# A change to a kernel

A Trainium2 kernel in raw Bass. Each change is traced through the code before it is run; then its result is given, and at the end why.

## The inputs

From the reference program:

~~~python
D_MODEL = 1024
BATCH = 1
SEQ = 128
DEPTH = 2
DEC_BATCH = 1
DEC_SEQ = 1024
PAST_LEN = 128
GRID_W = 64
N_MIXERS = 3
N_SC = len(range(0, DEPTH, N_MIXERS))
N_MLA = len(range(1, DEPTH, N_MIXERS))
N_HY = len(range(2, DEPTH, N_MIXERS))
D_FF = 4 * D_MODEL
MOD_CHUNKS = 6
EPS = 1e-6
N_HEADS = 16
QK_NOPE = 64
ROPE_DIM = 32
AXIS_ROPE = ROPE_DIM // 2
QK_DIM = QK_NOPE + ROPE_DIM
V_DIM = 64
Q_RANK = 384
KV_RANK = 256
ROPE_THETA = 10000.0
Q_BLOCK = 128
HY_EMB = 33
HY_BANDS = (HY_EMB - 1) // 2
HY_ORDER = 64
HY_TARGET = 1e-2
HY_FAST = 0.3
HY_SLOW = 1.5
kernel_name = 'hybrid_conv_mla_hyena_diffusion_step'
F32 = jnp.float32
~~~

The reference program's inputs, by name, type and shape:

~~~text
x_prompt: float32 [1, 128, 1024]
x_sample: float32 [1, 1024, 1024]
cache_ckv: float32 [1, 1, 128, 256]
cache_kpe: float32 [1, 1, 128, 32]
c: float32 [1, 1024]
c_ctx: float32 [1024]
norm1_g: float32 [2, 1024]
norm2_g: float32 [2, 1024]
mod_w: float32 [2, 1024, 6144]
mod_b: float32 [2, 6144]
mlp_w1: float32 [2, 1024, 4096]
mlp_w2: float32 [2, 4096, 1024]
sc_w_in: float32 [1, 1024, 3072]
sc_conv_w: float32 [1, 3, 1024]
sc_conv_b: float32 [1, 1024]
sc_w_out: float32 [1, 1024, 1024]
mla_w_dq: float32 [1, 1024, 384]
mla_q_norm_g: float32 [1, 384]
mla_w_uq: float32 [1, 384, 1536]
mla_w_dkv: float32 [1, 1024, 288]
mla_kv_norm_g: float32 [1, 256]
mla_w_ukv: float32 [1, 256, 2048]
mla_qn_g: float32 [1, 96]
mla_kn_g: float32 [1, 96]
mla_w_o: float32 [1, 1024, 1024]
hy_w_in: float32 [0, 1024, 3072]
hy_conv_w: float32 [0, 3, 3072]
hy_conv_b: float32 [0, 3072]
hy_f_w0: float32 [0, 33, 64]
hy_f_b0: float32 [0, 64]
hy_f_w1: float32 [0, 64, 64]
hy_f_b1: float32 [0, 64]
hy_f_w2: float32 [0, 64, 64]
hy_f_b2: float32 [0, 64]
hy_f_w3: float32 [0, 64, 2048]
hy_sin_freq: float32 [0, 64]
hy_bias: float32 [0, 1024]
hy_w_out: float32 [0, 1024, 1024]
~~~

## The kernel

This version passes the check below. Parts that the changes do not touch are left out, as marked.

~~~python
from contextlib import ExitStack
import concourse.bass as bass
from concourse import mybir
from concourse.alu_op_type import AluOpType as ALU
ACT = mybir.ActivationFunctionType
AX_X = mybir.AxisListType.X
F32 = mybir.dt.float32
F32R = mybir.dt.float32r
ds = bass.ds
P = 128
D = 1024
KT = D // P
NS, NP = 1024, 128
N = NS + NP
NT = N // P
TB = 384
BANK = 512
FF = 4 * D
HT = 4
CHUNKS = FF // (HT * P)
MODS = 6 * KT
FIRST_MODS = 2 * KT
MOD_SLOTS = 8
EPS = 1e-6
HEADS, NOPE, ROPE, QK, VD = 16, 64, 32, 96, 64
QR, KVR = 384, 256
QT, CT = QR // P, KVR // P
# ... lines 28 to 34 left out
WSLOT = 1024
LAYERS = 2
# ... lines 37 to 46 left out
MLP_BLOCKS = CHUNKS * BLOCKS_CHUNK
# ... lines 48 to 50 left out
B_LAT = B_MLP0 + MLP_BLOCKS
B_ATT = B_LAT + QT + CT + 1
# ... lines 53 to 62 left out
def block_dmas(b):
    if B_ATT <= b <= B_WO:
        return 3 if (b - B_ATT) % 2 == 0 else 2
    return 1
def block_words(b):
    if B_ATT <= b < B_WO:
        return QT * 2 * QK + CT * 2 * NOPE if (b - B_ATT) % 2 == 0 else CT * 2 * VD
    return WSLOT
def raw_loaded(b):
    return 16 * sum(block_dmas(k) for k in range(b % 2, b + 1, 2))
def block_stages(b):
    if B_ATT <= b < B_WO:
        return 0
    for start in (B_MLP0, B_MLP1):
        if start <= b < start + MLP_BLOCKS:
            return 1 if (b - start) % BLOCKS_CHUNK < HT else 2
    return 1
NORM_STAGES = {B_IN: 1, B_MLP0: 1, B_LAT: 1, B_ATT: 2, B_MLP1: 1}
# ... lines 81 to 85 left out
def attention_released(b):
    p, odd = divmod(b - B_ATT, 2)
# ... lines 88 to 90 left out
class Place:
    def __init__(self, **at):
        self.at, self.step, self.i = dict(at), {}, None
    def enter(self, i, **step):
        self.i, self.step, self.entered = i, step, dict(self.at)
    def leave(self, turns):
        for k, n in self.step.items():
            assert self.at[k] - self.entered[k] == n, (k, self.at[k] - self.entered[k], n)
            self.at[k] = self.entered[k] + n * turns
        for k in self.at:
            assert k in self.step or self.at[k] == self.entered[k], k
        self.i, self.step = None, {}
    def count(self, key, back=0, f=lambda n: n):
        n = self.at[key] - back
        v = f(n)
        if self.i is None or not self.step.get(key):
            return v
        return self.i * (f(n + self.step[key]) - v) + v
def build(nc, T, outs):
    y_prompt, y_sample, new_ckv, new_kpe = outs
    with ExitStack() as ctx:
        def sem(name):
            return ctx.enter_context(nc.semaphore(name))
# ... lines 114 to 124 left out
        ones = new("ones", [P, P])
        trig = new("trig", [P, 2, NT, ROPE])
        eps = new("eps", [P, 1])
# ... lines 128 to 130 left out
        cond = new("cond", [P, KT, 2])
        cond_tmp = new("cond_tmp", [P, KT, 2])
        gain = new("gain", [P, 4, KT, 2])
        rstd = new("rstd", [P, N])
# ... lines 135 to 142 left out
        w_raw = [new(f"w_raw{s}", [P, WSLOT]) for s in range(2)]
        w_hi = [new(f"w_hi{s}", [P, WSLOT], F32R) for s in range(2)]
        w_lo = [new(f"w_lo{s}", [P, WSLOT], F32R) for s in range(2)]
        G0 = cursor[0]
        v32 = new("v32", [P, KT, N])
        hid_hi = at("hid_hi", [P, HT, N], F32R, G0)
        hid_lo = at("hid_lo", [P, HT, N], F32R, G0 + HT * N * 4)
        mod_first = at("mod_first", [P, MOD_SLOTS, WSLOT], F32, G0)
# ... lines 151 to 159 left out
        x_in = at("x_in", [P, NT, D], F32, H0)
        vec_in = at("vec_in", [P, 2, P], F32, H0 + NT * D * 4)
        y_out = at("y_out", [P, NT, D], F32, H0)
# ... lines 163 to 168 left out
        mod_raw = [new(f"mod_raw{s}", [P, WSLOT]) for s in range(2)]
        TW = N + 4
        tmp = [new(f"tmp{s}", [P, TW]) for s in range(4)]
# ... lines 172 to 183 left out
        for s in range(PR):
            p32.append(new(f"p32_{s}", [P, BANK]))
            p_lo.append(at(f"p_lo{s}", [P, BANK], F32R, cursor[0] - BANK * 4))
            p_hi.append(new(f"p_hi{s}", [P, BANK], F32R))
        sums = new("sums", [P, N])
# ... lines 189 to 193 left out
        ps = nc.alloc_psum_tensor("ps", [P, 8 * BANK], F32)
        def bank(k, n=BANK):
            return ps[:, k * BANK:k * BANK + n]
        def stage_ps(s):
            return ps[:, 3 * (s % 2) * BANK:3 * (s % 2 + 1) * BANK].rearrange("p (t n) -> p t n", t=3)[:, :, 0:TB]
        def parts(s, tile):
            v = stage_ps(s)
# ... lines 201 to 206 stand in the diff
            return k % 3 * BANK
        def pv_ps(g, rows_, n):
            return ps[rows_, (5 + g % 3) * BANK:(5 + g % 3) * BANK + n]
        SEGS = ((0, NS, 0), (NS, N, 1))
        w_loaded = [sem(f"w_loaded{s}") for s in range(2)]
        m_loaded = [sem(f"m_loaded{s}") for s in range(2)]
        mf_loaded = [sem(f"mf_loaded{s}") for s in range(MOD_SLOTS)]
        x_loaded = [sem(f"x_loaded{s}") for s in range(3)]
        w_hi_done = sem("w_hi_done")
# ... lines 216 to 221 stand in the diff
        gains_in = sem("gains_in")
        vec_loaded = sem("vec_loaded")
        turn_mm = sem("turn_mm")
        turn_out = sem("turn_out")
        cond_act = sem("cond_act")
        cond_ready = sem("cond_ready")
# ... lines 228 to 233 left out
        h_lo_done = sem("h_lo_done")
# ... lines 235 to 271 left out
        def _(sp):
            L = Place(b=0, m=FIRST_MODS)
            def load(*pieces):
                s = L.at["b"] % 2
                for piece in pieces:
                    sp.lower_ap_dma(piece[3])
                if L.i is not None or L.at["b"] >= 2:
                    sp.wait_ge(w_lo_done, L.count("b", 1))
                for off, kt, n, src in pieces:
                    dst = w_raw[s][:, off:off + kt * n].rearrange("p (k n) -> p k n", k=kt)
                    sp.dma_start(dst, src).then_inc(w_loaded[s], 16)
                L.at["b"] += 1
            def load_mod(l, col):
                s = L.at["m"] % 2
# ... lines 286 to 292 stand in the diff
            for name, src in (("norm1_g", T["norm1_g"].rearrange("l (m p) -> (l m) p", p=P)),
                              ("norm2_g", T["norm2_g"].rearrange("l (m p) -> (l m) p", p=P)),
                              ("conv_w", T["sc_conv_w"].rearrange("l w (m p) -> (l w m) p", p=P)),
                              ("conv_b", T["sc_conv_b"].rearrange("l (m p) -> (l m) p", p=P)),
# ... lines 297 to 301 left out
                sp.dma_start(vec_in[a:z, 1, :], src).then_inc(vec_loaded, 16)
            sp.dma_start(ident[:, :], T["ident"]).then_inc(const_in, 16)
            xs = T["x_sample"][0].rearrange("(t p) n -> p t n", p=P)
            for g in range(2):
                sp.dma_start(x_in[:, 4 * g:4 * g + 4, :], xs[:, 4 * g:4 * g + 4, :]).then_inc(x_loaded[g], 16)
            sp.dma_start(x_in[:, NS // P, :], T["x_prompt"][0]).then_inc(x_loaded[2], 16)
            for m in range(FIRST_MODS):
                if m >= MOD_SLOTS:
                    sp.wait_ge(mod_mm, m - MOD_SLOTS + 1)
                sp.dma_start(mod_first[:, m % MOD_SLOTS, :].rearrange("p (k n) -> p k n", k=KT),
                             mod_v[0][:, :, m * P:(m + 1) * P]).then_inc(mf_loaded[m % MOD_SLOTS], 16)
            sp.dma_start(trig[:, :, :, :], T["trig"]).then_inc(gains_in, 16)
            sp.dma_start(kpe[:, CACHE_K, :], T["cache_kpe"][0, 0]).then_inc(gains_in, 16)
            sp.dma_start(g_q[:, :], T["mla_qn_g"].to_broadcast([P, QK])).then_inc(gains_in, 16)
            sp.dma_start(g_k[:, :], T["mla_kn_g"].to_broadcast([P, QK])).then_inc(gains_in, 16)
            def load_in(f, m):
                for k, part in enumerate((1, 2, 0)):
                    load((0, KT, P, win_v[:, :, ds(f * P + part * D, P)]))
                    load_mod(0, m * P + k * P)
            load_in(0, FIRST_MODS)
            load_in(1, FIRST_MODS + 3)
            with sp.Fori(1, KT // 2) as i:
                L.enter(i - 1, b=6, m=6)
                for f in range(2):
                    load_in(i * 2 + f, i * 6 + (FIRST_MODS + 3 * f))
                L.leave(KT // 2 - 1)
            with sp.Fori(0, KT // 2) as i:
                L.enter(i, b=2, m=2)
# ... lines 330 to 332 left out
                L.leave(KT // 2)
            def load_mlp(l, mods):
                with sp.Fori(0, CHUNKS) as c:
                    L.enter(c, b=2 * HT, m=6 if mods else 0)
                    for k in range(2 * HT):
                        if k < HT:
                            load((0, KT, P, w1_v[l][:, :, ds(c * HT * P + k * P, P)]))
                        else:
                            load((0, HT, 2 * P, w2_v[l][:, ds(c * HT, HT), (k - HT) * 2 * P:(k - HT + 1) * 2 * P]))
                        if mods and k < 6:
                            load_mod(1, c * 6 * P + k * P)
                    L.leave(CHUNKS)
            load_mlp(0, True)
            if LAYERS > 1:
                for col in (0, P):
                    load((0, KT, P, dq_v[:, :, col:col + P]))
                sp.wait_ge(stage_done, stages_through(B_LAT - 1))
                sp.dma_start(cache_in[:, :], T["cache_ckv"][0, 0]).then_inc(cache_loaded, 16)
# ... lines 351 to 353 left out
                with sp.Fori(0, PAIRS) as p:
                    L.enter(p, b=2)
# ... lines 356 to 359 left out
                    L.leave(PAIRS)
                load(*[(a * P, z - a, P, wo_v[:, a:z, 0:P]) for a, z in ((0, 3), (3, 6), (6, KT))])
                load((0, KT, P, wo_v[:, :, P:2 * P]))
                sp.wait_ge(sums_used, 3 + 3 * PAIRS)
                sp.dma_start(x[:, :, :], x_dram).then_inc(x_back, 16)
                with sp.Fori(1, KT // 2) as i:
                    L.enter(i - 1, b=2)
                    for j in range(2):
                        load((0, KT, P, wo_v[:, :, ds(i * 2 * P + j * P, P)]))
                    L.leave(KT // 2 - 1)
                load_mlp(1, False)
            for t in range(NT):
                sp.wait_ge(turn_out, TURNS - 2 * NT + 2 * t + 2)
                dst = y_prompt[0] if t == NT - 1 else y_sample[0, t * P:(t + 1) * P, :]
                sp.dma_start(dst, y_out[:, t, :]).then_inc(y_stored, 16)
# ... lines 375 to 383 stand in the diff
                pool.wait_ge(w_hi_done, L.count("b", -1))
                pool.tensor_tensor(w_lo[s][:, 0:words], w_raw[s][:, 0:words], w_hi[s][:, 0:words].bitcast(F32),
                                   ALU.subtract).then_inc(w_lo_done, 1)
                L.at["b"] += 1
            def split_pairs(n):
                with pool.Fori(0, n) as i:
                    L.enter(i, b=2)
                    split_lo()
                    split_lo()
                    L.leave(n)
            def p_low(head, j):
                n = NP if j == STEPS - 1 else BANK
                s = (head * STEPS + j) % PR
                pool.wait_ge(p_hi_done, A.count("j", -1))
# ... lines 398 to 404 stand in the diff
                done = {}
                for part, value, signal in ((v_hi[:, :, VD:2 * VD], 1.0, p_free), (v_lo[:, :, VD:2 * VD], 0.0, p_free),
                                            (qT_lo[0][QK:QROWS, :], 0.0, p_free),
                                            (qT_lo[1][QK:QROWS, :], 0.0, arena_ready),
# ... lines 409 to 414 left out
                split_lo(block_words(B_ATT))
                split_lo(block_words(B_ATT + 1))
                split_lo(block_words(B_ATT))
                with pool.Fori(0, PAIRS - 1) as p:
                    L.enter(p, b=2)
                    A.enter(p, j=2 * STEPS)
                    for head in range(2):
                        for j in range(STEPS):
                            p_low(head, j)
                            if j == SPLIT_AT:
                                split_lo(block_words(B_ATT + 1) if head == 0 else WSLOT)
                    A.leave(PAIRS - 1)
                    L.leave(PAIRS - 1)
# ... lines 428 to 430 left out
                split_lo()
                split_pairs((B_END - B_WO - 2) // 2)
        @block.scalar
        def _(act):
            L = Place(b=0, s=2, hid=0)
            C = dict(sq=0, acc=0, t=0, h=0)
            A = Place(j=0, u=0, r=0, p=0)
            def split_hi(words=WSLOT):
# ... lines 439 to 441 left out
                if B_ATT <= b - 2 < B_WO:
                    act.wait_ge(unit_done, L.count("b", 2, attention_released))
                elif L.i is not None or b >= 2:
# ... lines 445 to 447 left out
            def rms(src, n, width):
                for j in range(n):
                    before = C["acc"] + (max(j - 2, 1) if j >= 2 else 0)
                    if before:
                        act.wait_ge(acc_done, before)
                    act.activation(tmp[j % 2][:, 0:N], src(j), ACT.Square, scale=width ** -0.5).then_inc(sq_done, 1)
                C["acc"] += n - 1
# ... lines 455 to 463 stand in the diff
                    for a, z, c in SEGS:
                        ins = act.activation(h_hi[:, j, a:z], tmp[j % 2][:, a:z], ACT.Identity,
                                             bias=mod[:, shift + j, c:c + 1])
                    ins.then_inc(h_hi_done, 1)
                    C["t"] += 1
# ... lines 469 to 471 left out
            def out_blocks(apart=False):
# ... lines 473 to 479 left out
                with act.Fori(0, n) as i:
                    L.enter(i, b=2, s=2)
                    two()
                    L.leave(n)
            def chunk(last=False):
                for k in range(2 * HT):
                    if not (last and k == 2 * HT - 1):
                        split_hi()
                    if k < HT:
                        act.wait_ge(stage_done, L.count("s", 1))
                        act.activation(cols3(tmp[0][:, 0:N]), stage_ps(L.at["s"]), ACT.Relu).then_inc(relu_done, 1)
                        L.at["s"] += 1
                        act.wait_ge(stage_free, L.count("s"))
                        act.activation(hid_hi[:, k, :], tmp[1][:, 0:N], ACT.Copy).then_inc(hid_hi_done, 1)
# ... lines 494 to 496 left out
            def mlp(last=False):
                n = CHUNKS - 1 if last else CHUNKS
                with act.Fori(0, n) as c:
                    L.enter(c, b=2 * HT, s=3 * HT, hid=HT)
                    chunk()
                    L.leave(n)
                if last:
                    chunk(True)
            act.wait_ge(turn_out, 2)
            for k, name in enumerate(("c", "c_ctx")):
                a, z = VEC[name]
# ... lines 508 to 515 stand in the diff
                    if k % 3 == 0:
                        act.wait_ge(stage_done, L.count("s", 1))
                        act.wait_ge(stage_free, L.count("s"))
                        act.activation(cols3(tmp[0][:, 0:N]), stage_ps(L.at["s"]), ACT.Copy).then_inc(stage_free, 1)
                    L.at["s"] += 1
            with act.Fori(0, KT // 2) as i:
                L.enter(i, b=6, s=6)
                in_blocks()
                L.leave(KT // 2)
            act.wait_ge(stage_free, L.at["s"])
            split_rows(v32)
            out_blocks()
            norm(0, 1)
            mlp(last=LAYERS == 1)
            if LAYERS > 1:
                norm(1, 0)
                for k in range(QT + CT + 1):
                    split_hi(block_words(L.at["b"]))
                    L.at["s"] += 1
                    if k == 0:
                        act.wait_ge(h_lo_done, 4 * KT)
                        act.dma_start(x_dram, x[:, :, :]).then_inc(x_spilled, 16)
                act.wait_ge(stage_free, L.at["s"])
                rms(lambda j: ql[:, j, :], QT, QR)
# ... lines 540 to 543 left out
                rms(lambda j: ckv[:, j, 0:N], CT, KVR)
# ... lines 545 to 555 left out
                def v_units(k):
                    for a, z in groups(KTILES, 4):
                        b0 = unit_ps(k)
                        unit_high(v_cols(v_hi, a, z), ps[:, b0:b0 + (z - a) * 2 * VD].rearrange(
                            "p (t h n) -> p t h n", h=2, n=VD))
                        k += 1
                def turn_units(k, s):
                    for dst, tiles in ((qT_hi[s], NT), (kT_hi[s], KTILES)):
                        for a, z in groups(tiles, 4):
                            b0 = unit_ps(k)
                            unit_high(dst[0:QK, a * P:z * P], ps[0:QK, b0:b0 + (z - a) * P])
                            k += 1
                def token_rstd():
                    act.wait_ge(ssq_done, A.count("r", -1))
                    act.activation(r_tok[:, :], ssq[:, :], ACT.Sqrt, bias=eps[:, 0:1]).then_inc(r_root, 1)
                    A.at["r"] += 1
                def step(head, j):
                    n = NP if j == STEPS - 1 else BANK
# ... lines 574 to 581 left out
                def output(head, qb, p):
                    n = NP if qb == 2 else BANK
                    g = head * 3 + qb
                    to, of = (slice(h * VD, h * VD + VD) for h in (head, 1 - head))
                    cols = slice(qb * BANK, qb * BANK + n)
# ... lines 587 to 591 left out
                    act.activation(sums[to, cols], pv_ps(g, of, n), ACT.Copy).then_inc(o_free, 1)
                def pair(last, p):
                    for pos in range(2 * STEPS):
# ... lines 595 to 609 left out
                        if j == SPLIT_AT and not last:
                            split_hi(block_words(B_ATT + 1) if head == 0 else WSLOT)
# ... lines 612 to 618 left out
                split_hi(block_words(B_ATT + 1))
# ... lines 620 to 622 left out
                split_hi(block_words(B_ATT))
                A.at["u"] += U_MAX
                with act.Fori(0, PAIRS - 1) as p:
                    L.enter(p, b=2)
                    A.enter(p, j=2 * STEPS, u=U_PAIR, r=1, p=1)
                    pair(False, p)
                    A.leave(PAIRS - 1)
                    L.leave(PAIRS - 1)
# ... lines 631 to 634 left out
                norm(1, 1)
                mlp(last=True)
        @block.tensor
        def _(pe):
            L = Place(b=0, s=2, m=0, hid=0)
            C = dict(turn=0, acc=0, h=0)
            def three(outs, k, first, last, lhs, rhs):
                ins = None
                for n, (a, b) in enumerate(((0, 0), (0, 1), (1, 0))):
# ... lines 644 to 646 left out
            def stage(w0, tiles, src, ready=None):
                s, slot = L.at["s"], L.at["b"] % 2
                pe.wait_ge(stage_free, L.count("s", 1))
# ... lines 650 to 662 left out
                weights()
                stage(lambda k: k * P, KT, (h_hi, h_lo), ready)
                L.at["b"] += 1
            def h_ready(base):
                return lambda k: pe.wait_ge(h_lo_done, base + k + 1)
# ... lines 668 to 683 stand in the diff
                    pe.wait_ge(turn_out, out_free)
                for k, (src, rows_) in enumerate(pieces):
                    ins = pe.transpose(ps[:, b * BANK + k * P:b * BANK + k * P + rows_], src, ident[0:rows_, 0:rows_])
                ins.then_inc(turn_mm, 1)
                C["turn"] += 1
            def sum_squares(n):
# ... lines 690 to 696 stand in the diff
                L.at["s"] += 1
            def mlp(mods):
                hb = C["h"]
                with pe.Fori(0, CHUNKS) as c:
                    L.enter(c, b=2 * HT, s=3 * HT, m=6 if mods else 0, hid=HT)
                    for k in range(2 * HT):
                        if k < HT:
                            h_block(h_ready(hb) if k == 0 else None)
                        else:
                            weights()
                            for half in range(2):
                                def hid_ready(t):
                                    pe.wait_ge(hid_lo_done, L.count("hid", -t - 1))
                                stage(lambda t: t * 2 * P + half * P, HT, (hid_hi, hid_lo),
                                      hid_ready if k == HT and half == 0 else None)
                            L.at["b"] += 1
                        if mods and k < 6:
                            mod_next()
                    L.at["hid"] += HT
                    L.leave(CHUNKS)
            pe.wait_ge(vec_loaded, 16 * 9)
            pe.wait_ge(const_in, 16)
            turn([(vec_in[0:2 * MODS, 0, :], 2 * MODS)], 0)
            turn([(vec_in[0:VROWS, 1, :], VROWS)], 0)
            for t in range(NT):
                pe.wait_ge(x_loaded[t // 4], 16)
                for g in range(2):
# ... lines 724 to 733 stand in the diff
                    h_block(h_ready(0) if k == 0 else None)
                    mod_next()
                L.leave(KT // 2)
            C["h"] = KT
            def out_blocks(mods):
                with pe.Fori(0, KT // 2) as i:
                    L.enter(i, b=2, s=2, m=2 if mods else 0)
                    for k in range(2):
                        h_block(h_ready(C["h"]) if k == 0 else None)
                        if mods:
                            mod_next()
                    L.leave(KT // 2)
                C["h"] += KT
            out_blocks(True)
            sum_squares(KT)
            mlp(True)
            C["h"] += KT
            if LAYERS > 1:
                sum_squares(KT)
# ... lines 753 to 755 left out
                pe.wait_ge(mod_done, 2 * MODS)
                pe.wait_ge(cache_loaded, 16)
                turn([(cache_in[:, k * P:(k + 1) * P], P) for k in range(CT)], C["turn"] - 1)
                pe.wait_ge(stage_free, L.at["s"])
                for a, z in groups(NT, 4):
                    turn([(kpe_t[:, t * P:(t + 1) * P], P) for t in range(a, z)], C["turn"] - 1)
                sum_squares(QT)
                sum_squares(CT)
                pe.wait_ge(t_done, 3 * KT + QT + CT)
                turn([(ckv[:, k, NS:N], P) for k in range(CT)], C["turn"] - 1)
                A = Place(j=0, u=0, g=0, m=0, tok=0)
                C["h"] += QT + CT
                pe.wait_ge(h_lo_done, C["h"])
                pe.wait_ge(stage_free, L.at["s"])
                pe.wait_ge(arena_ready, 2)
                def unit(k):
                    back = 0 if k == 0 else 2
                    if A.i is not None or A.at["u"] > back:
# ... lines 774 to 778 left out
                def qk_units(k):
                    weights()
                    for a, z in groups(NT, 2):
                        b0 = unit(k)
                        for t in range(a, z):
                            out = ps[:, b0 + (t - a) * 2 * QK:b0 + (t - a + 1) * 2 * QK]
# ... lines 785 to 792 left out
                def kv_units(k, slot, w0):
                    for a, z in groups(KTILES, 4):
                        b0 = unit(k)
                        for t in range(a, z):
                            out = ps[:, b0 + (t - a) * 2 * VD:b0 + (t - a + 1) * 2 * VD].rearrange(
# ... lines 798 to 807 left out
                def turn_units(k, head):
                    pe.wait_ge(tok_ready, A.count("tok"))
                    for src, tiles in ((q_tok, NT), (k_tok, KTILES)):
                        for a, z in groups(tiles, 4):
                            b0 = unit(k)
                            for t in range(a, z):
                                ins = pe.transpose(ps[0:QK, b0 + (t - a) * P:b0 + (t - a + 1) * P],
# ... lines 815 to 817 left out
                def max_tile(s, t):
                    if t == 0:
                        pe.wait_ge(unit_free, A.count("u"))
                    if A.i is not None or A.at["m"] > 0:
                        pe.wait_ge(max_free, A.count("m"))
                    keys = [(PROMPT_K * P, P, 0)] if t == NT - 1 else [
                        (0, BANK, 0), (BANK, BANK, BANK), (CACHE_K * P, P, 2 * BANK)]
                    for c0, n, b0 in keys:
                        ins = pe.matmul(ps[:, b0:b0 + n], qT_hi[s][0:QK, t * P:(t + 1) * P],
# ... lines 827 to 829 left out
                def max_unit(k):
                    pe.wait_ge(max_free, A.count("m"))
                    b0 = unit(k)
                    unit_end(pe.transpose(ps[0:NT, b0:b0 + P], row_max[:, :], ident[:, :]))
# ... lines 834 to 897 left out
                with pe.Fori(0, PAIRS - 1) as p:
                    L.enter(p, b=2)
                    A.enter(p, j=2 * STEPS, u=U_PAIR, g=6, m=2 * NT, tok=1)
                    pair(False)
                    A.leave(PAIRS - 1)
                    L.leave(PAIRS - 1)
                pair(True)
                out_blocks(False)
                sum_squares(KT)
                mlp(False)
            pe.wait_ge(stage_free, L.at["s"])
# ... lines 909 to 913 left out
        def _(dve):
            L = Place(b=0, s=2, m=0, hid=0)
            S = Place(n=0)
            C = dict(turn=0, sq=0, t=0, h=0, acc=0)
            def own(ins):
# ... lines 919 to 924 stand in the diff
                dve.tensor_scalar(mod[:, ds(index, 1), :].rearrange("p a c -> p (a c)"), bank(b, 2),
                                  mod_bias[:, ds(index, 1)], None, ALU.add).then_inc(mod_done, 1)
                L.at["m"] += 1
            def turn_out_(outs):
                b = 6 + C["turn"] % 2
                dve.wait_ge(turn_mm, C["turn"] + 1)
                ins = outs(b * BANK)
                ins.then_inc(turn_out, 1)
                C["turn"] += 1
            def add_squares(n):
                for j in range(1, n):
                    dve.wait_ge(sq_done, C["sq"] + j + 1)
                    a = tmp[0] if j == 1 else tmp[2]
                    dve.tensor_tensor(tmp[2][:, 0:N], a[:, 0:N], tmp[j % 2][:, 0:N], ALU.add).then_inc(acc_done, 1)
                    C["acc"] += 1
                    dve.wait_ge(acc_done, C["acc"])
                C["sq"] += n
            def root():
# ... lines 943 to 949 stand in the diff
                g0 = VEC["norm1_g" if which == 0 else "norm2_g"][0] + layer * KT
# ... lines 951 to 958 stand in the diff
                        dve.wait_ge(h_lo_done, C["h"])
                    for a, z, c in SEGS:
                        ins = dve.scalar_tensor_tensor(tmp[j % 2][:, a:z], x[:, j, a:z], gain[:, n, j, c:c + 1],
                                                       rstd[:, a:z], ALU.mult, ALU.mult)
                    ins.then_inc(t_done, 1)
                    C["t"] += 1
                scaled(0)
                for j in range(KT):
                    if j + 1 < KT:
                        scaled(j + 1)
                    C["h"] += 1
                    dve.wait_ge(t_done, C["t"] - (1 if j + 1 < KT else 0))
                    dve.wait_ge(h_hi_done, C["h"])
                    for a, z, c in SEGS:
                        ins = dve.scalar_tensor_tensor(h_lo[:, j, a:z], tmp[j % 2][:, a:z],
                                                       mod[:, shift + j, c:c + 1], h_hi[:, j, a:z].bitcast(F32),
                                                       ALU.add, ALU.subtract)
                    ins.then_inc(h_lo_done, 1)
            def low_rows(dst, src, hi, n):
                for j in range(n):
                    C["h"] += 1
                    dve.wait_ge(h_hi_done, C["h"])
                    dve.tensor_tensor(dst[:, j, :], src[:, j, :], hi[:, j, :].bitcast(F32),
                                      ALU.subtract).then_inc(h_lo_done, 1)
            def residual(j, gate):
                dve.wait_ge(stage_done, L.count("s", 1))
                dve.wait_ge(stage_free, L.count("s"))
                tile = x[:, ds(j, 1), :].rearrange("p a n -> p (a n)")
                for v, xt, c in parts(L.at["s"], tile):
                    ins = dve.scalar_tensor_tensor(xt, v, mod[:, ds(gate, 1), c:c + 1].rearrange("p a c -> p (a c)"), xt,
                                                   ALU.mult, ALU.add)
                ins.then_inc(stage_free, 1)
                L.at["s"] += 1
            def out_blocks(layer, mods):
# ... lines 993 to 1007 stand in the diff
                            if k == 0:
                                dve.wait_ge(stage_free, L.count("s"))
                            else:
                                dve.wait_ge(hid_lo_done, L.count("hid"))
                            dve.scalar_tensor_tensor(cols3(tmp[1][:, 0:N]), stage_ps(L.at["s"]), 0.0,
                                                     cols3(tmp[0][:, 0:N]), ALU.max, ALU.mult).then_inc(stage_free, 1)
                            L.at["s"] += 1
                            dve.wait_ge(stage_free, L.count("s"))
                            dve.wait_ge(hid_hi_done, L.count("hid", -1))
                            dve.tensor_tensor(hid_lo[:, k, :], tmp[1][:, 0:N], hid_hi[:, k, :].bitcast(F32),
                                              ALU.subtract).then_inc(hid_lo_done, 1)
                            L.at["hid"] += 1
                        else:
                            for half in range(2):
                                j = (k - HT) * 2 + half
                                residual(j, gate + j)
                        if mods and k < 6:
                            mod_out(c * 6 + (MODS + k))
                    L.leave(CHUNKS)
            turn_out_(lambda b: dve.tensor_copy(mod_bias[:, :], ps[:, b:b + 2 * MODS]))
            turn_out_(lambda b: dve.tensor_copy(vec[:, :], ps[:, b:b + VROWS]))
            dve.wait_ge(cond_act, 1)
            own(dve.tensor_scalar(cond_tmp[:, :, :], cond_tmp[:, :, :], 1.0, None, ALU.add))
            own(dve.reciprocal(cond_tmp[:, :, :], cond_tmp[:, :, :]))
            for k, name in enumerate(("c", "c_ctx")):
                a, z = VEC[name]
                ins = dve.tensor_tensor(cond[:, :, k], cond_tmp[:, :, k], vec[:, a:z], ALU.mult)
            ins.then_inc(cond_ready, 1)
            for t in range(NT):
# ... lines 1037 to 1045 stand in the diff
                ins = dve.memset(pad[:, c:c + 1], 0.0)
            own(ins)
            taps, bias0 = VEC["conv_w"][0], VEC["conv_b"][0]
            W2 = N + 2
            with dve.Fori(0, KT // 2) as i:
# ... lines 1051 to 1058 stand in the diff
                           pad[:, 1 + 2 * TB:1 + NS], pad[:, NS + 3:N + 3]]
                    for o, (v, g, _) in zip(dst, parts(L.at["s"], tmp[0])):
                        ins = dve.tensor_tensor(o, v, g, ALU.mult)
# ... lines 1062 to 1067 stand in the diff
                                          vec[:, ds(i * 2 + (bias0 + f), 1)], ALU.mult, ALU.add))
                    for w in (1, 2):
                        own(dve.scalar_tensor_tensor(tmp[2][:, 0:W2], pad[:, w:w + W2], col[w], tmp[2][:, 0:W2],
                                                     ALU.mult, ALU.add))
                    dve.wait_ge(stage_done, L.count("s", 1))
                    out = v32[:, ds(i * 2 + f, 1), :].rearrange("p a n -> p (a n)")
                    cv = [tmp[2][:, 0:2 * TB].rearrange("p (t n) -> p t n", t=2), tmp[2][:, 2 * TB:NS],
                          tmp[2][:, NS + 2:W2]]
                    for c, (v, o, _) in zip(cv, parts(L.at["s"], out)):
                        ins = dve.tensor_tensor(o, v, c, ALU.mult)
                    ins.then_inc(stage_free, 1)
                    L.at["s"] += 1
                    mod_out(i * 6 + (FIRST_MODS + 3 * f + 2))
                S.leave(KT // 2)
                L.leave(KT // 2)
            low_rows(h_lo, v32, h_hi, KT)
            out_blocks(0, True)
            norm(0, 1)
            mlp(0, True)
            if LAYERS > 1:
                norm(1, 0)
                for dst in [ql[:, j, :] for j in range(QT)] + [ckv[:, j, 0:N] for j in range(CT)] + [kpe_t[:, :]]:
                    dve.wait_ge(stage_done, L.at["s"] - 1)
                    dve.tensor_copy(cols3(dst), stage_ps(L.at["s"])).then_inc(stage_free, 1)
                    L.at["s"] += 1
                turn_out_(lambda b: dve.tensor_copy(ckv[:, :, N:KEYS], ps[:, b:b + CT * P].rearrange(
                    "p (k n) -> p k n", k=CT)))
                for a, z in groups(NT, 4):
                    turn_out_(lambda b: dve.tensor_copy(kpe[:, a:z, :], ps[:, b:b + (z - a) * P].rearrange(
                        "p (k n) -> p k n", k=z - a)[:, :, P - ROPE:P]))
                def latent_norm(t, n, cols, g0, hi, lo):
                    add_squares(n)
                    root()
                    for j in range(n):
                        dve.scalar_tensor_tensor(t[:, j, 0:N], t[:, j, 0:N], vec[:, g0 + j:g0 + j + 1], rstd[:, :],
                                                 ALU.mult, ALU.mult).then_inc(t_done, 1)
# ... lines 1104 to 1108 left out
                turn_out_(lambda b: dve.tensor_copy(ckv_out[:, :], ps[:, b:b + KVR]))
# ... lines 1110 to 1113 left out
                def gains(g, tiles):
                    return g[:, NOPE:QK].unsqueeze(1).to_broadcast([P, tiles, ROPE])
                dve.tensor_tensor(rot_cos[:, :, :], trig[:, 0, :, :], gains(g_q, NT), ALU.mult)
                for s in range(2):
                    ins = dve.tensor_tensor(halves(rot_sin[:, :, :])[:, :, :, s, :], halves(trig[:, 1, :, :])[:, :, :, s, :],
                                            halves(gains(g_q, NT))[:, :, :, 1 - s, :], ALU.mult)
                dve.tensor_tensor(g_qk[:, :], g_q[:, 0:NOPE], g_k[:, 0:NOPE], ALU.mult)
                own(dve.tensor_tensor(kpe_rot[:, :, :], kpe[:, :, :], gains(g_k, KTILES), ALU.mult))
                dve.tensor_tensor(rot_a[:, :, :], kpe_rot[:, 0:NT, :], trig[:, 0, :, :], ALU.mult)
                for s in range(2):
                    ins = dve.tensor_tensor(halves(rot_b[:, :, :])[:, :, :, s, :],
                                            halves(kpe_rot[:, 0:NT, :])[:, :, :, 1 - s, :],
                                            halves(trig[:, 1, :, :])[:, :, :, s, :], ALU.mult)
                own(ins)
                own(dve.tensor_tensor(kpe_rot[:, 0:NT, :], rot_a[:, :, :], rot_b[:, :, :], ALU.add))
                dve.wait_ge(arena_ready, 2)
                for t in range(KTILES):
                    ins = dve.tensor_tensor_reduce(junk[:, :, :].rearrange("p a n -> p (a n)")[:, t * ROPE:(t + 1) * ROPE],
                                                   kpe[:, t, :], kpe[:, t, :], 1.0 / QK, 0.0, ALU.mult,
                                                   ALU.add, kpe_sq[:, t:t + 1])
                own(ins)
                dve.wait_ge(new_stored, 32)
                A = Place(j=0, u=0, g=0, m=0, r=0)
# ... lines 1137 to 1144 left out
                def v_units(k):
                    for a, z in groups(KTILES, 4):
                        b0 = unit_ps(k)
                        unit_low(v_cols(v_lo, a, z), ps[:, b0:b0 + (z - a) * 2 * VD].rearrange(
                            "p (t h n) -> p t h n", h=2, n=VD), v_cols(v_hi, a, z))
                        k += 1
                def turn_units(k, s):
                    for hi, lo, tiles in ((qT_hi[s], qT_lo[s], NT), (kT_hi[s], kT_lo[s], KTILES)):
                        for a, z in groups(tiles, 4):
                            b0 = unit_ps(k)
                            unit_low(lo[0:QK, a * P:z * P], ps[0:QK, b0:b0 + (z - a) * P], hi[0:QK, a * P:z * P])
                            k += 1
                def qk_units(k, before=None):
                    for i, (a, z) in enumerate(groups(NT, 2)):
                        if before is not None and i in (1, 3):
# ... lines 1160 to 1162 left out
                        unit_out(dve.tensor_copy(q_tok[:, a:z, :, :].rearrange("p t h n -> p (t h n)"),
                                                 ps[:, b0:b0 + (z - a) * 2 * QK]))
                        k += 1
                    if before is not None:
                        over_sums(2, before)
                    for a, z in groups(KTILES, 4):
                        dve.wait_ge(unit_done, A.count("u", -1))
                        b0 = unit_ps(k)
                        unit_out(dve.tensor_copy(k_tok[:, a:z, :, 0:NOPE], ps[:, b0:b0 + (z - a) * 2 * NOPE].rearrange(
                            "p (t h n) -> p t h n", h=2, n=NOPE)))
                        k += 1
                def squares(lo, hi):
                    for i in range(lo, min(hi, 2 * NT + 2 * KTILES)):
# ... lines 1176 to 1180 left out
                        ins = dve.tensor_tensor_reduce(junk[:, i - lo, 0:n], row, row, 1.0 / QK, 0.0, ALU.mult, ALU.add,
                                                       ssq[:, i:i + 1])
                    own(ins)
                def squares_end():
                    k = ssq[:, 2 * NT:].rearrange("p (t h) -> p t h", h=2)
                    dve.tensor_tensor(k, k, kpe_sq[:, :].unsqueeze(2).to_broadcast([P, KTILES, 2]),
                                      ALU.add).then_inc(ssq_done, 1)
                def rotate_and_scale():
                    for h in range(2):
                        qr = q_tok[:, :, h, NOPE:QK]
                        dve.tensor_tensor(rot_a[:, :, :], qr, rot_cos[:, :, :], ALU.mult)
                        for s in range(2):
                            ins = dve.tensor_tensor(halves(rot_b[:, :, :])[:, :, :, s, :], halves(qr)[:, :, :, 1 - s, :],
                                                    halves(rot_sin[:, :, :])[:, :, :, s, :], ALU.mult)
                        own(ins)
                        own(dve.tensor_tensor(qr, rot_a[:, :, :], rot_b[:, :, :], ALU.add))
                    kn = k_tok[:, :, :, 0:NOPE].rearrange("p t h n -> p (t h) n")
                    own(dve.tensor_tensor(kn, kn, g_qk[:, :].unsqueeze(1).to_broadcast([P, 2 * KTILES, NOPE]), ALU.mult))
# ... lines 1199 to 1202 left out
                    dve.tensor_tensor(q, q, r_tok[:, 0:2 * NT].unsqueeze(2).to_broadcast([P, 2 * NT, QK]), ALU.mult)
# ... lines 1204 to 1210 left out
                def max_out(t):
                    n = NP if t == NT - 1 else NS + P
                    dve.wait_ge(max_mm, A.count("m", -1))
                    dve.tensor_reduce(row_max[:, t:t + 1], ps[:, 0:n], AX_X, ALU.max).then_inc(max_free, 1)
# ... lines 1215 to 1222 left out
                def over_sums(qb, p):
# ... lines 1224 to 1227 left out
                    dve.tensor_tensor(o, o, sums[:, cols], ALU.mult).then_inc(sums_used, 1)
# ... lines 1229 to 1252 left out
                for qb in range(3):
                    dve.memset(sums[:, qb * BANK:min((qb + 1) * BANK, N)], 1.0).then_inc(sums_used, 1)
# ... lines 1255 to 1280 left out
            dve.wait_ge(stage_free, L.at["s"])
# ... lines 1282 to 1323 left out
~~~

## The check

Each version is built for the chip and then run in the instruction-level simulator with its race detector on. The run must end, and the outputs must be finite and agree with the reference within bounds. A version can fail by a data race, a semaphore race, a deadlock, NaN or inf, wrong values, a read of memory that it has not written, or a refusal by the build. The simulator fills memory that was never written with NaN and refuses most reads of bytes that still belong to an earlier tile.

## Change 1, to the kernel above

~~~diff
--- before.py
+++ after.py
@@ -201,6 +201,8 @@
             return [(v[:, 0:2, :], tile[:, 0:2 * TB].rearrange("p (t n) -> p t n", t=2), 0),
                     (v[:, 2, 0:NS - 2 * TB], tile[:, 2 * TB:NS], 0),
                     (v[:, 2, NS - 2 * TB:TB], tile[:, NS:N], 1)]
+        mod_prod = tmp[3][:, 0:WSLOT]
+        mod_part = rstd[:, 0:2 * P].rearrange("p (c n) -> p c n", c=2)
         def cols3(tile):
             return tile.rearrange("p (t n) -> p t n", t=3)
         def unit_ps(k):
@@ -216,6 +218,8 @@
         w_lo_done = sem("w_lo_done")
         mod_mm = sem("mod_mm")
         mod_done = sem("mod_done")
+        mod_product = sem("mod_product")
+        mod_reduced = sem("mod_reduced")
         stage_done = sem("stage_done")
         stage_free = sem("stage_free")
         const_in = sem("const_in")
@@ -286,7 +290,7 @@
                 src = mod_v[l][:, :, ds(col, P)]
                 sp.lower_ap_dma(src)
                 if L.i is not None or L.at["m"] >= FIRST_MODS + 2:
-                    sp.wait_ge(mod_mm, L.count("m", 1))
+                    sp.wait_ge(mod_reduced, L.count("m", FIRST_MODS))
                 sp.dma_start(mod_raw[s][:, :].rearrange("p (k n) -> p k n", k=KT), src).then_inc(m_loaded[s], 16)
                 L.at["m"] += 1
             sp.dma_start(vec_in[0:2 * MODS, 0, :], T["mod_b"].rearrange("l (m p) -> (l m) p", p=P)).then_inc(vec_loaded, 16)
@@ -375,9 +379,10 @@
             sp.wait_ge(y_stored, 16 * NT)
         @block.gpsimd
         def _(pool):
-            L = Place(b=0)
+            L = Place(b=0, m=FIRST_MODS)
             A = Place(j=0)
-            pool.memset(ones[:, :], 1.0).then_inc(stage_free, 1)
+            pool.memset(ones[:, 0:P // 2], 1.0).then_inc(mod_reduced, 1)
+            pool.memset(ones[:, P // 2:P], 1.0).then_inc(stage_free, 1)
             pool.memset(eps[:, :], EPS).then_inc(stage_free, 1)
             def split_lo(words=WSLOT):
                 s = L.at["b"] % 2
@@ -398,7 +403,29 @@
                 pool.tensor_tensor(p_lo[s][:, 0:n], p32[s][:, 0:n], p_hi[s][:, 0:n].bitcast(F32),
                                    ALU.subtract).then_inc(p_lo_done, 1)
                 A.at["j"] += 1
-            split_pairs((B_ATT if LAYERS > 1 else B_LAT) // 2)
+            def mod_products():
+                m = L.at["m"]
+                raw = mod_raw[m % 2][:, :].rearrange("p (k n) -> p k n", k=KT)
+                pool.wait_ge(m_loaded[m % 2], L.count("m", 0, lambda n: 16 * ((n - FIRST_MODS) // 2 + 1)))
+                pool.wait_ge(mod_reduced, L.count("m", FIRST_MODS - 1))
+                for c, out in enumerate((mod_prod.rearrange("p (k n) -> p k n", k=KT), raw)):
+                    ins = pool.tensor_tensor(out, raw, cond[:, :, c:c + 1].to_broadcast([P, KT, P]), ALU.mult)
+                ins.then_inc(mod_product, 1)
+                L.at["m"] += 1
+            def blocks(turns, n, mods):
+                with pool.Fori(0, turns) as i:
+                    L.enter(i, b=n, m=mods)
+                    for k in range(n):
+                        split_lo()
+                        if k < mods:
+                            mod_products()
+                    L.leave(turns)
+            pool.wait_ge(cond_ready, 1)
+            blocks(KT // 2, 6, 6)
+            blocks(KT // 2, 2, 2)
+            blocks(CHUNKS, 2 * HT, 6)
+            if LAYERS > 1:
+                split_pairs((B_ATT - B_LAT) // 2)
             if LAYERS > 1:
                 pool.wait_ge(h_lo_done, 4 * KT + QT + CT)
                 pool.wait_ge(x_spilled, 16)
@@ -455,9 +482,10 @@
                 act.wait_ge(stage_done, L.at["s"] - 1)
                 act.activation(cols3(rstd[:, :]), stage_ps(L.at["s"]), ACT.Sqrt, bias=eps[:, 0:1]).then_inc(stage_free, 1)
                 L.at["s"] += 1
-            def norm(layer, which):
-                act.wait_ge(stage_free, L.at["s"])
-                rms(lambda j: x[:, j, :], KT, D)
+            def norm(layer, which, sums=True):
+                if sums:
+                    act.wait_ge(stage_free, L.at["s"])
+                    rms(lambda j: x[:, j, :], KT, D)
                 shift = layer * MODS + 3 * which * KT
                 for j in range(KT):
                     act.wait_ge(t_done, C["t"] + 1)
@@ -508,8 +536,9 @@
                 ins = act.activation(cond_tmp[:, :, k], vec[:, a:z], ACT.Exp, scale=-1.0)
             ins.then_inc(cond_act, 1)
             act.wait_ge(turn_out, 2 + 2 * NT)
+            rms(lambda j: x[:, j, :], KT, D)
             split_hi()
-            norm(0, 0)
+            norm(0, 0, False)
             def in_blocks():
                 for k in range(6):
                     split_hi()
@@ -668,16 +697,21 @@
             def mod_tile(raw, loaded, count):
                 b = 6 + L.at["m"] % 2
                 pe.wait_ge(loaded, count)
-                if L.i is not None or L.at["m"] >= 2:
-                    pe.wait_ge(mod_done, L.count("m", 1))
+                if L.at["m"] >= 2:
+                    pe.wait_ge(mod_done, L.at["m"] - 1)
                 for k in range(KT):
                     ins = pe.matmul(bank(b, 2), raw[:, k * P:(k + 1) * P], cond[:, k, :], start=k == 0, stop=k == KT - 1)
                 ins.then_inc(mod_mm, 1)
                 L.at["m"] += 1
             def mod_next():
-                m = L.at["m"]
-                mod_tile(mod_raw[m % 2], m_loaded[m % 2],
-                         L.count("m", 0, lambda n: 16 * ((n - FIRST_MODS) // 2 + 1)))
+                pe.wait_ge(mod_reduced, L.count("m", FIRST_MODS - 2))
+                pe.wait_ge(mod_done, L.count("m", 1))
+                b = 6 + L.at["m"] % 2
+                for c in range(2):
+                    ins = pe.matmul(ps[:, b * BANK + c:b * BANK + c + 1], mod_part[:, c, :], ones[:, 0:1],
+                                    start=True, stop=True)
+                ins.then_inc(mod_mm, 1)
+                L.at["m"] += 1
             def turn(pieces, out_free):
                 b = 6 + C["turn"] % 2
                 if out_free > 0:
@@ -690,7 +724,7 @@
                 s = L.at["s"]
                 C["acc"] += n - 1
                 pe.wait_ge(acc_done, C["acc"])
-                pe.wait_ge(stage_free, s - 1)
+                pe.wait_ge(stage_free, max(s - 1, 2))
                 for t in range(3):
                     ins = pe.matmul(stage_ps(s)[:, t, :], ones[:, :], tmp[2][:, t * TB:(t + 1) * TB], start=True, stop=True)
                 ins.then_inc(stage_done, 1)
@@ -724,10 +758,9 @@
                     turn([(x_in[:, t, (4 * g + k) * P:(4 * g + k + 1) * P], P) for k in range(4)], C["turn"] - 1)
             pe.wait_ge(cond_ready, 1)
             pe.wait_ge(turn_out, C["turn"])
+            sum_squares(KT)
             for m in range(FIRST_MODS):
                 mod_tile(mod_first[:, m % MOD_SLOTS, :], mf_loaded[m % MOD_SLOTS], 16 * (m // MOD_SLOTS + 1))
-            pe.wait_ge(stage_free, 2)
-            sum_squares(KT)
             with pe.Fori(0, KT // 2) as i:
                 L.enter(i, b=6, s=6, m=6)
                 for k in range(6):
@@ -919,6 +952,12 @@
                 ins.then_inc(dve_self, 1)
                 S.at["n"] += 1
                 dve.wait_ge(dve_self, S.count("n"))
+            def mod_reduce():
+                raw = mod_raw[L.at["m"] % 2][:, :]
+                dve.wait_ge(mod_product, L.count("m", FIRST_MODS - 1))
+                for c, prod in enumerate((mod_prod, raw)):
+                    ins = dve.tensor_reduce(mod_part[:, c, :], prod.rearrange("p (k n) -> p n k", k=KT), AX_X, ALU.add)
+                ins.then_inc(mod_reduced, 1)
             def mod_out(index):
                 dve.wait_ge(mod_mm, L.count("m", -1))
                 b = 6 + L.at["m"] % 2
@@ -943,7 +982,7 @@
                 L.at["s"] += 1
                 dve.wait_ge(stage_free, L.at["s"])
                 own(dve.reciprocal(rstd[:, :], rstd[:, :]))
-            def norm(layer, which):
+            def norm(layer, which, sums=True):
                 n = 2 * layer + which
                 scale = layer * MODS + (3 * which + 1) * KT
                 dve.wait_ge(mod_done, scale + KT)
@@ -951,8 +990,9 @@
                 gv = vec[:, g0:g0 + KT].unsqueeze(2).to_broadcast([P, KT, 2])
                 own(dve.scalar_tensor_tensor(gain[:, n, :, :], mod[:, scale:scale + KT, :], 1.0, gv,
                                              ALU.add, ALU.mult))
-                add_squares(KT)
-                root()
+                if sums:
+                    add_squares(KT)
+                    root()
                 shift = layer * MODS + 3 * which * KT
                 def scaled(j):
                     if C["h"]:
@@ -993,15 +1033,20 @@
                 with dve.Fori(0, KT // 2) as i:
                     L.enter(i, s=2, m=2 if mods else 0)
                     for k in range(2):
+                        if mods:
+                            mod_reduce()
                         residual(i * 2 + k, i * 2 + (layer * MODS + 2 * KT + k))
                         if mods:
                             mod_out(i * 2 + (5 * KT + k))
                     L.leave(KT // 2)
             def mlp(layer, mods):
                 gate = layer * MODS + 5 * KT
+                dve.wait_ge(h_lo_done, C["h"])
                 with dve.Fori(0, CHUNKS) as c:
                     L.enter(c, s=3 * HT, hid=HT, m=6 if mods else 0)
                     for k in range(2 * HT):
+                        if mods and k < 6:
+                            mod_reduce()
                         if k < HT:
                             dve.wait_ge(stage_done, L.count("s", 1))
                             dve.wait_ge(relu_done, L.count("hid", -1))
@@ -1037,9 +1082,11 @@
                 for g in range(2):
                     turn_out_(lambda b: dve.tensor_copy(x[:, 4 * g:4 * g + 4, t * P:(t + 1) * P],
                                                         ps[:, b:b + 4 * P].rearrange("p (k n) -> p k n", k=4)))
+            add_squares(KT)
+            root()
             for m in range(FIRST_MODS):
                 mod_out(m)
-            norm(0, 0)
+            norm(0, 0, False)
             pad = tmp[1]
             dve.wait_ge(h_lo_done, C["h"])
             for c in (0, NS + 1, NS + 2, N + 3):
@@ -1051,8 +1098,10 @@
                 L.enter(i, s=6, m=6)
                 S.enter(i, n=6)
                 for f in range(2):
+                    mod_reduce()
                     L.at["s"] += 1
                     mod_out(i * 6 + (FIRST_MODS + 3 * f))
+                    mod_reduce()
                     dve.wait_ge(stage_done, L.count("s", 1))
                     dve.wait_ge(stage_free, L.count("s"))
                     dst = [pad[:, 1:1 + 2 * TB].rearrange("p (t n) -> p t n", t=2),
@@ -1062,6 +1111,7 @@
                     ins.then_inc(stage_free, 1)
                     L.at["s"] += 1
                     mod_out(i * 6 + (FIRST_MODS + 3 * f + 1))
+                    mod_reduce()
                     dve.wait_ge(stage_free, L.count("s"))
                     col = [vec[:, ds(i * 2 + (taps + w * KT + f), 1)] for w in range(3)]
                     own(dve.tensor_scalar(tmp[2][:, 0:W2], pad[:, 0:W2], col[0],
~~~

### Trace

**Step 1. The hunks.**
1. `mod_prod` aliases `tmp[3][:, 0:1024]`; `mod_part` aliases `rstd[:, 0:256]`.
2. New semaphores `mod_product` and `mod_reduced`.
3. SP `load_mod` waits on `mod_reduced` instead of `mod_mm`.
4. Pool splits the `ones` memset; the first half increments `mod_reduced`.
5. Pool `mod_products` writes `mod_prod` and `mod_raw` in place; `blocks` replaces `split_pairs`.
6. ACT `norm` gains `sums`; the first `rms` moves before `split_hi()`.
7. PE `mod_tile` uses a static wait; `mod_next` becomes two one-column matmuls into bank 6 or 7.
8. `sum_squares` waits `max(s - 1, 2)` and moves before the `mod_tile` loop; `pe.wait_ge(stage_free, 2)` goes.
9. DVE gains `mod_reduce`, called in the in-loop, `out_blocks` and `mlp`; `mlp` gains a wait on `h_lo_done`; `add_squares` and `root` move before the first `mod_out`.

**Step 2. Semaphore values.** Write r = m − 16. `mod_reduced` is 1 after the memset and r + 2 after reduce r.
- SP load r waits `mod_reduced` ≥ r, so reduce r − 2 is done. That reduce is the last reader of slot r % 2. Loads r = 0, 1 have no wait.
- Pool waits `m_loaded` ≥ 16·(r//2 + 1): 16, 16, 32 for r = 0, 1, 2. It also waits `mod_reduced` ≥ r + 1, so reduce r − 1 has left `mod_prod`.
- DVE waits `mod_product` ≥ r + 1, which is product r.
- PE waits `mod_reduced` ≥ r + 2 (reduce r) and `mod_done` ≥ m − 1, which frees bank 6 + m % 2 from mod m − 2.

Pool totals 24 + 8 + 48 = 80 products (`CHUNKS` = 8), and 16 + 80 = 96 = `2 * MODS`, the value PE waits for later. The split count is 24 + 8 + 64 = 96 blocks plus (B_ATT − B_LAT)/2 = 3 pairs. The definition of `B_MLP0` is left out.

Two engines increment `mod_reduced`. Reduce 0 waits on product 0, which waits `mod_reduced` ≥ 1, so the memset increment comes first and each value has one source.

**Step 3. Is `mod_part` rewritten while PE reads it?** Reduce r + 1 stands after `mod_out` of r in every loop. `mod_out` begins with `dve.wait_ge(mod_mm, L.count("m", -1))`, which is matmul r. Reduce 0 has no earlier reader. That wait closes it.

**Step 4. Does `mod_part` collide with `rstd`?**
- First in-loop reduce: `scaled(j)` of `norm(0, 0)` read `rstd`, and `dve.wait_ge(h_lo_done, C["h"])` stands before the loop, after the `t_done` waits.
- `norm(0, 1)`: ACT's Sqrt writes all of `rstd` after `stage_done` of `sum_squares`. That waits `acc_done`, which DVE raises after the last `mod_out` of `out_blocks` and its wait on `mod_mm`. The last PE read of `mod_part` therefore precedes the Sqrt.
- First `mlp` reduce: the new `dve.wait_ge(h_lo_done, C["h"])` covers the readers.
- `norm(1, 0)`: the same chain as `norm(0, 1)` follows mod 95.

No reduce falls between a `root()` and its `scaled` calls.

**Step 5. The two Pool products.** The first reads `raw` and writes `mod_prod`. The second, `pool.tensor_tensor(out, raw, ...)` with `out` = `raw`, overwrites `raw` with no wait in between, and only the second increments. This is a write after a read on one engine. The Trainium skill, "GPSIMD Engine Reference", states that each Q7 core serves its own 16 partitions and starts the next instruction after finishing its share, and that the hazard lies in partitions written by another core. Both instructions keep each partition on its own core, so on a chip the read of `raw` ends before its overwrite. The same order puts the `mod_prod` write before the increment. All operands are fp32 in SBUF. `cond` is covered by `pool.wait_ge(cond_ready, 1)`.

**Step 6. Other users of `tmp[3]` and `mod_raw`.** No printed line uses `tmp[3]` elsewhere. Aliases in lines 172 to 183 are left out. Products end with mod 95, before attention begins.

**Step 7. `ones` before its reads.** `stage_free` ≥ 2 counts the second `ones` memset and the `eps` memset. `sum_squares` at s = 2 waits max(1, 2) = 2, which replaces the removed wait. The first half signals another semaphore, but it precedes the second half on the same cores by the per-core order of step 5. `mod_next` reads `ones[:, 0:1]` after `mod_reduced` ≥ 2, which includes that memset's own increment.

**Step 8. Start-up order.**
- ACT waits `turn_out` ≥ 20, then `rms` writes squares in step with `acc_done`.
- DVE finishes the turns, runs `add_squares`, then `root`, which waits for ACT's Sqrt.
- PE runs `sum_squares` (stage 2, banks 0 to 2), then `mod_tile` 0 and 1, and tile 2 waits `mod_done` ≥ 1, which DVE gives after `root`.

The Sqrt needs only `stage_done` ≥ 1. Nothing in this chain loops back. The removed `act.wait_ge(stage_free, 2)` protected `eps`, and `stage_done` ≥ 1 now implies it through PE's wait.

**Step 9. Is there a cycle in the in-loop?** Block b pairs with r = b.
- SP order: load 0, mod 0, load 1, mod 1, load 2 (needs `w_lo_done` ≥ 1), mod 2 (needs reduce 0).
- Pool order: split 0, product 0, split 1, product 1 (needs reduce 0).
- DVE: reduce 0 needs product 0, then `mod_out` needs PE, which runs block 0 and then `mod_next` 0.
- ACT: `split_hi` 0 runs before `norm`. In the loop it runs one ahead, so hi 1 comes before the copy of stage 3.
- That copy waits `stage_done` ≥ 2 and `stage_free` ≥ 3. PE block 1 (s = 4) waits `stage_free` ≥ 3 and lo 1. Pool reaches split 1 after product 0.
- Hi b + 1 needs load b + 1, which stands behind mod b. Mod b needs reduce b − 2, which is already past.
- Reduce b needs split b and so hi b, which needs PE stage b − 2.

Reduce 1 precedes the DVE multiply of stage 4, but product 1 needs nothing from stage 4. Reduce 2 needs hi 2, and ACT issues it after the copy of stage 3. Trip 1 begins with hi 7 after hi 6, then the copy waits `stage_free` ≥ 9, which DVE gives after reduce 5. Every dependency points backwards.

**Step 10. `out_blocks` and `mlp`.** Reduce b needs hi b. ACT issues hi 32 before `norm(0, 1)`, or in left-out lines 473 to 479. In `chunk`, hi b + 1 precedes the Relu of block b, so reduce b comes before the wait on `relu_done` without needing it. Reduce k + 1 follows `hid_lo` k and needs hi k + 1, already issued. For k = 6 and 7 Pool splits only. Reduce 24 needs hi 24, issued in the last `in_blocks` trip before `split_rows`. SP's mod loads run 2 per trip in `out_blocks` and 6 per chunk in `mlp`, as on Pool.

**Step 11. Values and PSUM.** The product is W[p, k, n]·cond[p, k, c]. The view `"p (k n) -> p n k"` reduces over k into `mod_part[p, c, n]`. The matmul with `ones[:, 0:1]` sums over p into partition n, column c, the layout `bank(b, 2)` had before. The second `start=True` clears the bank's written-bits. The Trainium skill, "PSUM — Partial Sum Buffer", states that this clears bits and not data, and nothing accumulates afterwards, so column 0 survives. Whether an fp32 matmul with one column is accepted the Trainium skill does not say. `turn` reuses banks 6 and 7 after `pe.wait_ge(mod_done, 2 * MODS)`.

**Step 12. Weighing.** No printed line gives a certain fault, and the counts agree on the first, middle and last trips. The riskiest new access is the in-place Pool overwrite of `mod_raw` directly after a read of it, for which this trace has only per-core order. Next comes the first `ones` half read by `sum_squares`, closed by the same order and `max(s - 1, 2)`. A strict race detector could flag either. The `rstd` alias is closed by the waits listed in step 4. The forecast is a pass.

Verdict before the run: it passes the check (chance of passing: 66 in 100).

### Result

The version passed the check.

## Why change 1 passed

A near version failed with a data race:

~~~text
RaceCondition: Single-core race (core 0)
READ(eps_52) without proper synchronization with prior op WRITE(eps_52) which is Pool instruction #7, but this READ is only synchronized with Pool instructions through #6.
Prior Instruction I-658 :  PL Memset out=[dt.float32@eps_52_set:[[1, 128], [1, 1]]] mode=Const constant=897988541  update:S[mod_reduced]++1
Current Instruction I-1169 : ACT Activation wait:S[stage_done]>=1 out=[dt.float32@rstd_59_set:[[1152, 128], [1, 1152]]] in=[dt.float32@ps_set:[[4096, 128], [512, 3], [1, 384]], dt.float32@eps_52_set:[[1, 128], [1, 1]], 1, 0] func=ActivationFunctionType.Sqrt  update:S[stage_free]++1
~~~

From that version to this one:

~~~diff
--- before.py
+++ after.py
@@ -382,7 +382,7 @@
             L = Place(b=0, m=FIRST_MODS)
             A = Place(j=0)
-            pool.memset(ones[:, 0:P // 2], 1.0).then_inc(stage_free, 1)
+            pool.memset(ones[:, 0:P // 2], 1.0).then_inc(mod_reduced, 1)
             pool.memset(ones[:, P // 2:P], 1.0).then_inc(stage_free, 1)
-            pool.memset(eps[:, :], EPS).then_inc(mod_reduced, 1)
+            pool.memset(eps[:, :], EPS).then_inc(stage_free, 1)
             def split_lo(words=WSLOT):
                 s = L.at["b"] % 2
~~~

The weakest place was the set-up memsets on Pool, where the change adds a third memset and must give `mod_reduced` its starting value of 1. ACT reads `eps[:, 0:1]` as the Sqrt bias after waiting on `stage_done`. The first `rms` no longer runs behind `act.wait_ge(stage_free, L.at["s"])`, which protected `eps` in the kernel before the change. What orders the read now is a chain: the `eps` memset increments `stage_free`, `sum_squares` waits `max(s - 1, 2)` = 2 at s = 2, and its matmul raises `stage_done`.

The deciding line is `pool.memset(eps[:, :], EPS).then_inc(stage_free, 1)`. In the near version both `ones` halves made up the count of 2, and the `eps` memset signalled `mod_reduced`, on which no wait of that chain depends. The message shows this: the write of `eps_52` is Pool instruction #7 with `update:S[mod_reduced]++1`, and the Sqrt, waiting `stage_done>=1`, is synchronized only through #6.

The rule comes from the code and the message: a reader's waits cover it up to the last Pool compute instruction that they count, directly or, as here, through another engine's wait. With the last memset counted, the earlier `ones` half is covered too. The Trainium skill, "Trainium Architecture — The Big Picture", states that engines synchronize only through semaphores. The effect on a chip: not run.

The trace in hindsight. Steps 7 and 8 decided it: `stage_free` ≥ 2 counts the `eps` memset, and PE's wait carries that to the Sqrt through `stage_done`.

The pass settles, for the simulator alone, the doubts on the in-place Pool overwrite of `mod_raw`, the first `ones` half and the one-column fp32 matmul; on a chip they are not run. Step 12 ranked the overwrite first and left `eps` out, although the near version failed there.

Resting on left-out lines: the block totals in step 2, `tmp[3]` in step 6, the waits inside `split_hi` in step 9, the place of hi 32 in step 10. Step 4's "last PE read" of `mod_part` means the last before that norm.

To carry over. When set-up memsets are split or given other semaphores, or a wait on their semaphore is removed, list which instructions make up each counted value and follow every constant, such as `eps`, to its first reader on another engine.
